# A change to a kernel

A Trainium2 kernel in raw Bass. Each change is traced through the code before it is run; then its result is given, and at the end why.

## The inputs

From the reference program:

~~~python
D_MODEL = 1024
BATCH = 1
SEQ = 512
DEPTH = 2
N_MIXERS = 2
N_HGRN_LAYERS = (DEPTH + 1) // 2
N_ATTN_LAYERS = DEPTH // 2
HGRN_EXPAND = 128
HGRN_HEADS = D_MODEL // HGRN_EXPAND
HGRN_KEY_DIM = HGRN_EXPAND
HGRN_VAL_DIM = D_MODEL // HGRN_HEADS
HGRN_QK_WIDTH = HGRN_HEADS * HGRN_KEY_DIM
HGRN_V_WIDTH = HGRN_HEADS * HGRN_VAL_DIM
HGRN_IN_WIDTH = 2 * HGRN_QK_WIDTH + 2 * HGRN_V_WIDTH
HGRN_CHUNK = 64
ATTN_HEAD_DIM = 128
DILATED_GROUPS = ((128, 1), (512, 4), (2048, 16))
HEADS_PER_GROUP = 4
N_GROUPS = len(DILATED_GROUPS)
ATTN_HEADS = HEADS_PER_GROUP * N_GROUPS
ATTN_WIDTH = ATTN_HEADS * ATTN_HEAD_DIM
ROPE_THETA = 10000.0
D_FF = ((8 * D_MODEL // 3 + 255) // 256) * 256
NORM_EPS = 1e-6
DEPTH_2 = 1
D_RNN = D_MODEL
RG_HEADS = 4
RG_BLOCK = D_RNN // RG_HEADS
RG_C = 8.0
CONV4_WIDTH = 4
D_CONV = D_MODEL
CONV3_WIDTH = 3
D_FF_2 = ((8 * D_MODEL + 3 * 256 - 1) // (3 * 256)) * 256
PLE_DIM = 256
EPS = 1e-6
W_IN = sum(IN_SPLITS)
_drawn_inputs = setup_inputs
def setup_inputs(seed=0):
    out = dict(first_inputs(seed))
    for name, value in second_inputs(seed + 1).items():
        if name != "x":
            out[name + "_2"] = value
    return out
def setup_inputs(seed=0):
    import zlib
    import numpy as np
    out = dict(_drawn_inputs(seed))
    spreads = {}
    factors = {'hgrn_out_norm': 3.08,
     'b_rg_r_2': 61.482,
     'b_rg_i_2': 32.893,
     'g_ple_2': 7.301,
     'norm_ffn': 3.586,
     'attn_w_qkv': 3.229,
     'attn_w_out': 3.226}
    for name, (base, spread) in spreads.items():
        noise = np.random.default_rng([zlib.crc32(name.encode()), seed]).standard_normal(out[name].shape)
        drawn = base * np.exp(spread * noise) if base else spread * noise
        out[name] = __import__('jax').numpy.asarray(drawn.astype(out[name].dtype))
    for name, factor in factors.items():
        out[name] = (out[name] * factor).astype(out[name].dtype)
    return out
~~~

## The kernel

This version passes the check below. Parts that the changes do not touch are left out, as marked.

~~~python
from contextlib import ExitStack
import numpy as np
import concourse.bass as bass
from concourse import mybir
F32 = mybir.dt.float32
F32R = mybir.dt.float32r
U8 = mybir.dt.uint8
ALU = mybir.AluOpType
ACT = mybir.ActivationFunctionType
AX_X = mybir.AxisListType.X
P = 128
S = 512
# ... lines 13 to 16 left out
TT = S // P
# ... lines 18 to 23 left out
LEVELS = (64, 32, 16, 8, 4, 2, 1)
# ... lines 25 to 66 left out
GRP = group_plan()
PAIRS = HG // 2
STEPS = len(LEVELS) + 1
# ... lines 70 to 88 left out
    def step(self, ins):
        ins.then_inc(self.sem, 1)
        self.k += 1
    def settle(self):
        self.eng.wait_ge(self.sem, self.now())
    def link(self, ins):
        self.step(ins)
        self.settle()
    def enter(self, i, per):
        self.base += self.k
        self.k, self.i, self.per = 0, i, per
    def leave(self, n):
        assert self.k == self.per, f"{self.k} steps in the body, {self.per} stated"
        self.base += self.per * n
        self.k, self.i = 0, None
FIRST_CUTS = (0, 2, 4, KC)
def build(nc, wall, x_t, p_t, vecs_d, ident_d, cs_d, lmask_d, amask_d, sel_d, out_t):
    with ExitStack() as ctx:
        UNIT = 4 * S
        def sb(name, shape, dt=F32):
            return ctx.enter_context(nc.sbuf_tensor(name, shape, dt))
        def sem(name):
            return ctx.enter_context(nc.semaphore(name))
        h = sb("h", [P, KC, S])
        raw = sb("raw", [P, 2, PANEL])
        w_hi = sb("w_hi", [P, 2, PANEL], F32R)
        w_lo = sb("w_lo", [P, 2, PANEL], F32R)
        sq = sb("sq", [P, 2, S])
        region = {"un": (nc.sbuf_base + 31) // 32 * 32}
        un = sb("un", [P, 2, S])
        ssq = sb("ssq", [P, S])
        region["ssq2"] = (nc.sbuf_base + 31) // 32 * 32
        ssq2 = sb("ssq2", [P, S])
        rstd2 = sb("rstd2", [P, S])
        rstd = sb("rstd", [P, S])
        rcol = sb("rcol", [P, 2 * TT])
        ones = sb("ones", [P, P])
        ident = sb("ident", [P, P])
        vecs = sb("vecs", [P, V_ALL])
        eps = sb("eps", [P, 1])
        lb = sb("lb", [P, 6, KC])
        spl = sb("spl", [P, 6, KC])
        lmask = sb("lmask", [P, len(LEVELS) + 1, P], U8)
        amask = sb("amask", [P, 4, P])
        sel = sb("sel", [GH, GH, P])
        mst = sb("mst", [P, AH, TT])
        lst = sb("lst", [P, AH, TT])
        cols = sb("cols", [P, 8, TT])
        k_endt, state = (t[:, 0:3 * P].rearrange("p (c d) -> p c d", d=P) for t in (ssq, ssq2))
        sb("pad", [P, 16])
        region["u"] = (nc.sbuf_base + 31) // 32 * 32
        sb("region_u", [P, 2 * KC * S])
        region["a"] = (nc.sbuf_base + 31) // 32 * 32
        sb("region_a", [P, 2 * FT * S])
        def place(name, where, unit, shape, dt=F32):
            return nc.alloc_sbuf_tensor_at(name, shape, dt, offset=region[where] + int(unit * UNIT))
        u_hi = place("u_hi", "u", 0, [P, KC, S], F32R)
        u_lo = place("u_lo", "u", KC, [P, KC, S], F32R)
        act_hi = place("act_hi", "a", 0, [P, FT, S], F32R)
        act_lo = place("act_lo", "a", FT, [P, FT, S], F32R)
        o_hi = place("o_hi", "a", 0, [P, HG, S], F32R)
        forget = place("forget", "a", 6, [P, 2 * S])
        o_lo = place("o_lo", "a", 8, [P, HG, S], F32R)
        query = place("query", "a", 14, [P, 2 * S])
        q_dec = [place(f"q_dec{e}", "a", 16 + 2 * e, [P, 2 * S]) for e in range(2)]
        key = [place(f"key{e}", "a", 20 + 2 * e, [P, 2 * S]) for e in range(2)]
# ... lines 155 to 161 stand in the diff
        o_raw = place("o_raw", "a", 0, [P, AH, S])
        ao_hi = place("ao_hi", "a", 12, [P, AH, S], F32R)
        ao_lo = place("ao_lo", "a", 24, [P, AH, S], F32R)
        cs = place("cs", "a", 36, [P, 2, S])
        rot = place("rot", "a", 38, [P, 2, S])
        s_ab = [place("s_a", "a", 40, [P, TT, P]), place("s_b", "a", 41, [P, TT, P])]
        pt_a = place("pt_a", "a", 42, [P, TT, P])
        pt_b = place("pt_b", "a", 43, [P, TT, P])
        mrow = place("mrow", "a", 12, [GH, 3, S])
        lrow = place("lrow", "a", 12, [GH, 3, S])
        erow = place("erow", "a", 36, [GH, 3, S])
        trow = place("trow", "a", 39, [GH, S])
        x4 = place("x4", "a", 0, [P, KC, S])
        x4_hi = place("x4_hi", "a", 8, [P, KC, S], F32R)
        x4_lo = place("x4_lo", "a", 16, [P, KC, S], F32R)
        rr = place("rr", "a", 24, [P, KC, S])
        cc = place("cc", "a", 32, [P, KC, S])
        m2 = place("m2", "a", 8, [P, KC, S])
        m_hi = place("m_hi", "a", 8, [P, KC, S], F32R)
        m_lo = place("m_lo", "a", 16, [P, KC, S], F32R)
        asq = place("asq", "a", 40, [P, 2, S])
        gel = place("gel", "a", 42, [P, 2, S])
        side = place("side", "a", 0, [P, KC, S])
        sgate = place("sgate", "a", 8, [P, KC, S])
        sq8 = place("sq8", "a", 16, [P, KC, S])
        p_hi = place("p_hi", "ssq2", 0, [P, 2, S], F32R)
        p_lo = place("p_lo", "un", 0, [P, 2, S], F32R)
        PB = [ctx.enter_context(nc.psum_tensor(f"bank{i}", [P, S], F32)) for i in range(8)]
        MS = PB[4]
        def pair(g):
            return PB[2 * (g % 2)], PB[2 * (g % 2) + 1]
        def token_bank(n_th, t):
            return PB[6 + t] if n_th == 0 and t < 2 else PB[t]
        raw_loaded = [sem("raw_loaded0"), sem("raw_loaded1")]
        x_loaded = [sem(f"x_loaded{j}") for j in range(KC // 2)]
        vecs_loaded = sem("vecs_loaded")
        p_loaded = sem("p_loaded")
        const_loaded = sem("const_loaded")
        cs_loaded = sem("cs_loaded")
        out_stored = sem("out_stored")
        hi_ready = sem("hi_ready")
        lo_ready = sem("lo_ready")
        panel_done = sem("panel_done")
        group_free = sem("group_free")
        consts_ready = sem("consts_ready")
        waits_apart = sem("waits_apart")
        act_chain = sem("act_chain")
        dve_chain = sem("dve_chain")
        masks_ready = sem("masks_ready")
        h_ready = sem("h_ready")
        sq_ready = sem("sq_ready")
        sum_added = sem("sum_added")
        ms_ready = sem("ms_ready")
        rstd_ready = sem("rstd_ready")
        gains_joined = sem("gains_joined")
        first_loaded = [sem(f"first_loaded{n}") for n in range(len(FIRST_CUTS) - 1)]
        x0_loaded = sem("x0_loaded")
        first_hi = sem("first_hi")
        uhi_ready = sem("uhi_ready")
        u_ready = sem("u_ready")
        sgin_ready = sem("sgin_ready")
        sg_ready = sem("sg_ready")
        r4_ready = sem("r4_ready")
        t5_ready = sem("t5_ready")
        r5_ready = sem("r5_ready")
        fin_ready = sem("fin_ready")
# ... lines 228 to 239 left out
        lev_done = sem("lev_done")
        lev_free = sem("lev_free")
# ... lines 242 to 256 left out
        qk_ready = sem("qk_ready")
        s_done = sem("s_done")
        max_ready = sem("max_ready")
        p_ready = sem("p_ready")
        pt_done = sem("pt_done")
        pt_ready = sem("pt_ready")
        pv_done = sem("pv_done")
        oraw_ready = sem("oraw_ready")
        mrows_done = sem("mrows_done")
        mrow_ready = sem("mrow_ready")
        sums_ready = sem("sums_ready")
        lrows_done = sem("lrows_done")
        lrow_ready = sem("lrow_ready")
        row_diff = sem("row_diff")
        row_exp = sem("row_exp")
        row_sum = sem("row_sum")
        row_inv = sem("row_inv")
        fac_ready = sem("fac_ready")
        fac_done = sem("fac_done")
        prod_ready = sem("prod_ready")
        aohi_ready = sem("aohi_ready")
        ao_ready = sem("ao_ready")
        rx_scaled = sem("rx_scaled")
        rx_tapped = sem("rx_tapped")
        x4_made = sem("x4_made")
        x4_upper = sem("x4_upper")
        merged_ready = sem("merged_ready")
        mhi_ready = sem("mhi_ready")
        x4_ready = sem("x4_ready")
        decay_ready = sem("decay_ready")
        m2_ready = sem("m2_ready")
        mult_ready = sem("mult_ready")
        ig_ready = sem("ig_ready")
        xi_ready = sem("xi_ready")
        sgc_ready = sem("sgc_ready")
        gel_ready = sem("gel_ready")
        mg_ready = sem("mg_ready")
        lam_exp = sem("lam_exp")
        lb_exp = sem("lb_exp")
        lb_in = sem("lb_in")
        pf_ready = sem("pf_ready")
        sgate_ready = sem("sgate_ready")
        gate_done = sem("gate_done")
        side_done = sem("side_done")
        gained = sem("gained")
        last_half = sem("last_half")
        rstd_out = sem("rstd_out")
        out_ready = sem("out_ready")
        out_ready_pool = sem("out_ready_pool")
        def wait_apart(eng, s, value):
            eng.wait_ge(s, value)
            eng.sem_inc(waits_apart, 1)
        def vec(first, j):
            return vecs[:, first + j:first + j + 1]
        def vec_i(first, i, step, s):
            return vecs[:, bass.ds(i * step + (first + s), 1)]
        def span_of(l):
            return 1 << (l - 1)
        def decay_at(p, l):
            m = span_of(l)
            if m == 1:
                return forget[:]
            at = 2 * S - 4 * S // m
            return decay[p % 2][:, at:at + 2 * S // m]
        def halves_of(t, l):
# ... lines 322 to 327 stand in the diff
            return t[:, :, 0:1].to_broadcast(to), t[:, :, 1:2].to_broadcast(to)
        def tail_bank(hd):
            return PB[5] if hd == HG - 1 else PB[7]
        def root_bank(hd):
            return PB[6] if hd == HG - 1 else MS
        def root_of(hd):
            return rstd if hd == HG - 1 else rstd2
        def keys_turned(hd):
            t = decay[0][:, 0:3 * P].rearrange("p (c d) -> p c d", d=P)
            return t if hd == HG - 1 else k_endt
        def states_of(hd):
            t = decay[0][:, S:S + 3 * P].rearrange("p (c d) -> p c d", d=P)
            return t if hd == HG - 1 else state
        def score_bank(hd):
            return PB[5] if hd < GH else PB[5 + hd % 2]
        def turn_bank(hd):
            return PB[7] if hd < GH or hd % 2 == 0 else MS
        def weigh_bank(hd):
            return PB[7] if hd < GH else PB[(4, 5, 6, 7, 2, 3, 2, 3)[hd - GH]]
        def factor_bank(hd):
            return PB[(5, 6, 7, 4)[hd % 4]]
        def scores_of(hd):
            return s_ab[0 if hd < GH else hd % 2]
        def turned_scores(hd):
            return pt_a[:] if hd < GH else aqk[:, AH + hd, :].rearrange("p (n c) -> p n c", c=P)
        def rows_of(bank, g):
            src = bank[0:GH, :]
            return src.rearrange("p (r a) -> p r a", r=TT) if g else src
        def row_out(t, g):
            return by_four(t[:, g, :]) if g else t[:, g, :]
        def by_four(t):
            return t.rearrange("p (a r) -> p r a", r=TT)
        def rx_banks(t):
            return [PB[n] for n in ((0, 1), (2, 3), (6, 7), (4, 5))[t]]
        block = ctx.enter_context(nc.Block())
        @block.sync
        def _(sp):
            def load_panels(a, b):
                n = (b - a) // 2
                with sp.Fori(0, n) as i:
                    for s in range(2):
                        sp.wait_ge(lo_ready, i * 2 + (a + s - 1))
                        sp.dma_start(raw[:, (a + s) % 2, :], wall[i * 2 + (a + s)]).then_inc(raw_loaded[(a + s) % 2], 16)
                if (b - a) % 2:
                    sp.wait_ge(lo_ready, b - 2)
                    sp.dma_start(raw[:, (b - 1) % 2, :], wall[b - 1]).then_inc(raw_loaded[(b - 1) % 2], 16)
            x_v = x_t.rearrange("(k p) s -> p k s", p=P)
            def first_weights(n):
                a, b = FIRST_CUTS[n], FIRST_CUTS[n + 1]
                sp.dma_start(raw[:, 0, a * HALF:b * HALF], wall[MIX[0]][:, a * HALF:b * HALF])\
                    .then_inc(first_loaded[n], 16)
            first_weights(0)
            sp.dma_start(h[:, 0, :], x_v[:, 0, :]).then_inc(x0_loaded, 16)
            sp.dma_start(vecs[:], vecs_d).then_inc(vecs_loaded, 16)
            sp.dma_start(h[:, 1, :], x_v[:, 1, :]).then_inc(x_loaded[0], 16)
            first_weights(1)
            for j in range(1, KC // 2):
                sp.dma_start(h[:, 2 * j:2 * j + 2, :], x_v[:, 2 * j:2 * j + 2, :]).then_inc(x_loaded[j], 16)
                if j == 1:
                    first_weights(2)
            sp.dma_start(raw[:, 1, :], wall[MIX[1]]).then_inc(raw_loaded[1], 16)
            sp.dma_start(ident[:], ident_d).then_inc(const_loaded, 16)
            sp.dma_start(amask[:], amask_d).then_inc(const_loaded, 16)
            sp.dma_start(lmask_f[:], lmask_d).then_inc(const_loaded, 16)
            sp.dma_start(sel[:], sel_d).then_inc(const_loaded, 16)
# ... lines 393 to 414 left out
        def _(pool):
# ... lines 416 to 439 left out
            def decays(p):
# ... lines 441 to 443 left out
                for l in range(2, STEPS + 1):
                    if l > 2:
                        pool.wait_ge(decay_made, (STEPS - 1) * p + l - 2)
                    t = decay_at(p, l - 1).rearrange("p (n two) -> p n two", two=2)
                    nc.gpsimd.tensor_tensor(decay_at(p, l), t[:, :, 0], t[:, :, 1], ALU.mult).then_inc(decay_made, 1)
            def fold_keys(p, l):
                pool.wait_ge(lev_done, 2 * STEPS * p + 2 * l + 2)
                if l > 1:
                    pool.wait_ge(decay_made, (STEPS - 1) * p + l - 1)
                low = halves_of(key[p % 2], l)[0]
# ... lines 454 to 468 left out
            for p in range(PAIRS):
# ... lines 470 to 484 left out
                else:
                    for l in range(3, STEPS):
# ... lines 487 to 493 left out
        def _(act):
# ... lines 495 to 528 left out
            def norm_scale(m):
# ... lines 530 to 539 left out
                if m in (0, 2):
                    ch.step(af(c, PB[5][:, 0:2 * TT if m == 2 else TT], ACT.Ln, bias=eps[:, 0:1], scale=1.0 / DM))
# ... lines 542 to 630 left out
            def tail(hd, step):
                if step == 0:
                    keys_by_token(hd)
                elif step == 2:
                    head_squares(hd)
                elif step == 3:
                    root(hd)
            for p in range(PAIRS):
                if p:
                    conv(7 + 3 * p)
                for l in range(STEPS):
# ... lines 642 to 678 left out
            def halves(g, t):
                for c in range(2):
                    bank = pair(GRP[f"a{g}"] + t)[c]
                    act.wait_ge(qk_ready, 4 * g + t)
                    af(rot[0:64, c, :], bank[64:128, :], ACT.Copy)
                    af(rot[64:128, c, :], bank[0:64, :], ACT.Copy).then_inc(rot_ready, 1)
            def values(g, c):
                act.wait_ge(tok_done, TT * (2 + g) + c + 1)
                k = (TT if g else 0) + c
                ins = af(av[:, g, c, :], PB[c][:], ACT.Copy, scale=rcol[:, k:k + 1])
# ... lines 689 to 851 left out
        def _(dve):
# ... lines 853 to 908 left out
            dve.wait_ge(vecs_loaded, 16)
            for j in range(KC):
                lower(0, j)
            row = [vecs[:, V_LB + KC * k:V_LB + KC * (k + 1)] for k in range(3)]
            lam = vecs[:, V_LAM:V_LAM + KC]
            ch.link(tt(lb[:, 3, :], row[0], row[1], ALU.max))
            ch.link(tt(lb[:, 3, :], lb[:, 3, :], row[2], ALU.max))
            for k in range(3):
                ins = tt(lb[:, k, :], row[k], lb[:, 3, :], ALU.subtract)
            ins.then_inc(lb_in, 1)
            ch.link(ts(spl[:, 2, :], lam, -1.0, None, ALU.mult))
            ch.link(ts(spl[:, 0, :], spl[:, 2, :], 0.0, None, ALU.max))
            tt(spl[:, 1, :], lam, spl[:, 2, :], ALU.min).then_inc(lb_in, 1)
            for j in range(KC):
                sums(0, j)
            twin = vecs[:, GAIN[TWIN] + KC:GAIN[TWIN] + 2 * KC]
            tt(twin, vecs[:, GAIN[TWIN]:GAIN[TWIN] + KC], twin, ALU.mult).then_inc(gains_joined, 1)
            dve.wait_ge(lb_exp, 1)
            ch.link(tt(lb[:, 3, :], lb[:, 0, :], lb[:, 1, :], ALU.add))
            ch.link(tt(lb[:, 3, :], lb[:, 3, :], lb[:, 2, :], ALU.add))
            ch.link(nc.vector.reciprocal(lb[:, 4, :], lb[:, 3, :]))
            ch.link(tt(lb[:, 0, :], lb[:, 0, :], lb[:, 4, :], ALU.mult))
            ch.link(ts(lb[:, 1, :], lb[:, 0, :], -1.0, 1.0, ALU.mult, ALU.add))
            dve.wait_ge(rstd_ready, 1)
            def both_scaled(n, t, ready, before):
                for c in range(2):
                    ins = tt(t[:, c * S:(c + 1) * S], pair(n)[c][:], rstd[:], ALU.mult)
                ins.then_inc(ready, 1)
                dve.wait_ge(ready, before + 1)
                dve.sem_inc(group_free, 1)
            def forget_in(p):
                dve.wait_ge(panel_done, at_f(p) + 1)
                if p:
                    dve.wait_ge(kend_ready, (STEPS - 1) * (p - 1) + 1)
                    dve.wait_ge(decay_made, (STEPS - 1) * (p - 1) + 1)
                both_scaled(at_f(p), forget, fin_ready, p)
            def forgets(p):
                dve.wait_ge(fsig_ready, p + 1)
                for a in range(2):
                    t = forget[:, a * S:(a + 1) * S]
                    ins = ts(t, t, lb[:, 1, 2 * p + a:2 * p + a + 1], lb[:, 0, 2 * p + a:2 * p + a + 1], ALU.mult, ALU.add)
                ins.then_inc(forget_ready, 1)
            def keys(p):
                dve.wait_ge(forget_ready, p + 1)
                if p > 1:
                    dve.wait_ge(ket_done, 2 * p - 2)
                ts(key[p % 2][:], forget[:], -1.0, 1.0, ALU.mult, ALU.add).then_inc(key_ready, 1)
            def query_in(p):
                dve.wait_ge(panel_done, at_q(p) + 1)
                if p:
                    dve.wait_ge(lev_done, 2 * STEPS * (p - 1) + 2)
                both_scaled(at_q(p), query, qin_ready, p)
            def first_decay(p):
                dve.wait_ge(query_ready, p + 1)
                if p > 1:
                    dve.wait_ge(o_done, 2 * p - 2)
                tt(q_dec[p % 2][:], query[:], forget[:], ALU.mult).then_inc(qdec_ready, 1)
            def fold_queries(p, l):
                dve.wait_ge(lev_done, 2 * STEPS * p + 2 * l + 2)
                dve.wait_ge(qdec_ready, STEPS * p + l)
                if l > 1:
                    dve.wait_ge(decay_made, (STEPS - 1) * p + l - 1)
                high = halves_of(q_dec[p % 2], l)[1]
                tt(high, high, ends_of(p, l)[0], ALU.mult).then_inc(qdec_ready, 1)
            def gate_in(p):
# ... lines 974 to 991 stand in the diff
                dve.wait_ge(kv_done, hd + 1)
                dve.wait_ge(decay_made, (STEPS - 1) * (hd // 2 + 1))
                if hd:
                    dve.wait_ge(o_done, hd)
                ch.link(cp(to[:, 0, :], bank[:, 0:P]))
                for c in range(1, 3):
                    ins = stt(to[:, c, :], to[:, c - 1, :], ends[:, c:c + 1], bank[:, c * P:(c + 1) * P],
                              ALU.mult, ALU.add)
                    if c == 1:
                        ch.link(ins)
                ins.then_inc(states_ready, 1)
            def head_out(hd):
                dve.wait_ge(orstd_ready, hd + 1)
                stt(un[:, 0, :], tail_bank(hd)[:], vec(V_HG, 0), root_of(hd)[:], ALU.mult, ALU.mult).then_inc(on_ready, 1)
                dve.wait_ge(on_ready, hd + 1)
                dve.wait_ge(gate_ready, hd // 2 + 1)
                ch.link(tt(un[:, 1, :], un[:, 0, :], gate[:, hd % 4, :], ALU.mult))
                ch.link(cp(o_hi[:, hd, :], un[:, 1, :]))
                tt(o_lo[:, hd, :], un[:, 1, :], o_hi[:, hd, :].bitcast(F32), ALU.subtract).then_inc(oh_ready, 1)
            def tail(hd, step):
                if step == 1:
                    chunk_states(hd)
                elif step == 3:
                    head_out(hd)
            forget_in(0)
            query_in(0)
            forgets(0)
            keys(0)
            first_decay(0)
            dve.wait_ge(lam_exp, 1)
            ch.link(ts(spl[:, 2, :], spl[:, 1, :], 2.0, None, ALU.add))
            ch.link(nc.vector.reciprocal(spl[:, 3, :], spl[:, 2, :]))
            ch.link(tt(spl[:, 1, :], spl[:, 1, :], spl[:, 3, :], ALU.mult))
            ch.link(tt(spl[:, 2, :], spl[:, 1, :], spl[:, 1, :], ALU.mult))
            ch.link(ts(spl[:, 3, :], spl[:, 2, :], 1.0 / 19, 1.0 / 17, ALU.mult, ALU.add))
            for k in (15, 13, 11, 9, 7, 5, 3, 1):
                ch.link(tt(spl[:, 3, :], spl[:, 3, :], spl[:, 2, :], ALU.mult))
                ch.link(ts(spl[:, 3, :], spl[:, 3, :], 1.0 / k, None, ALU.add))
            ch.link(tt(spl[:, 3, :], spl[:, 3, :], spl[:, 1, :], ALU.mult))
            ch.link(stt(spl[:, 0, :], spl[:, 3, :], 2.0, spl[:, 0, :], ALU.mult, ALU.add))
            ch.link(ts(spl[:, 0, :], spl[:, 0, :], RG_C, None, ALU.mult))
            ts(spl[:, 4, :], spl[:, 0, :], -1.0, None, ALU.mult)
            ts(spl[:, 5, :], spl[:, 0, :], -2.0, None, ALU.mult)
            dve.wait_ge(const_loaded, 64)
            cp(lmask[:], lmask_f[:]).then_inc(masks_ready, 1)
            dve.wait_ge(masks_ready, 1)
            for p in range(PAIRS):
# ... lines 1039 to 1048 stand in the diff
                        if l == 2:
                            forget_in(p + 1)
                        elif l == 3:
                            forgets(p + 1)
                        elif l == 5:
                            keys(p + 1)
                            query_in(p + 1)
                        elif l == 7:
                            first_decay(p + 1)
            gate_in(PAIRS - 1)
            chunk_states(HG - 2)
            chunk_states(HG - 1)
            head_out(HG - 2)
            head_out(HG - 1)
            residual(PAN["hgrn_out"], GRP["hgrn_out"], 1, 0, 1)
            ffn(0, 1, 1)
            def rotate(g, t):
                grp = GRP[f"a{g}"] + t
                for c in range(2):
                    j = (t // 2) * AH + GH * g + 2 * (t % 2) + c
                    dve.wait_ge(rot_ready, 2 * (4 * g + t) + c + 1)
                    ch.step(tt(un[:, c, :], pair(grp)[c][:], cs[:, 0, :], ALU.mult))
                    ch.link(tt(rot[:, c, :], rot[:, c, :], cs[:, 1, :], ALU.mult))
                    ins = tt(aqk[:, j, :], un[:, c, :], rot[:, c, :], ALU.add)
                ins.then_inc(qk_ready, 1)
                dve.wait_ge(qk_ready, 4 * g + t + 1)
                dve.sem_inc(group_free, 1)
            def spread(k, n=TT):
                return amask[:, k:k + 1, :].to_broadcast([P, n, P])
            def maxima(hd):
                r = 4 * (hd % 2)
                s_h = scores_of(hd)
                dve.wait_ge(s_done, hd + 1)
                bank = score_bank(hd)[:].rearrange("p (n c) -> p n c", c=P)
                ch.step(tt(s_h[:], bank, spread(0 if hd < 2 * GH else 2), ALU.add))
                if hd < GH:
                    prev = PB[6][:, P:S].rearrange("p (n c) -> p n c", c=P)
                    ch.step(tt(s_ab[1][:, 1:TT, :], prev, spread(1, TT - 1), ALU.add))
                ch.settle()
                ch.step(nc.vector.tensor_reduce(cols[:, r, :], s_h[:], AX_X, ALU.max))
                if hd < GH:
                    ch.link(nc.vector.tensor_reduce(cols[:, r + 3, 1:TT], s_ab[1][:, 1:TT, :], AX_X, ALU.max))
                    ch.step(tt(cols[:, r, 1:TT], cols[:, r, 1:TT], cols[:, r + 3, 1:TT], ALU.max))
                ch.settle()
                cp(mst[:, hd, :], cols[:, r, :])
                ts(cols[:, r + 1, :], cols[:, r, :], -ATT_SCALE, None, ALU.mult).then_inc(max_ready, 1)
            def head_sums(hd):
                r = 4 * (hd % 2)
                dve.wait_ge(p_ready, hd + 1)
                ch.link(cp(lst[:, hd, :], cols[:, r + 2, :]))
                if hd < GH:
                    ch.link(tt(lst[:, hd, 1:TT], cols[:, r + 2, 1:TT], cols[:, r + 3, 1:TT], ALU.add))
            def attended(hd):
                dve.wait_ge(pv_done, hd + 1)
                cp(o_raw[:, hd, :], weigh_bank(hd)[:]).then_inc(oraw_ready, 1)
            dve.wait_ge(cs_loaded, 16)
            dve.wait_ge(rstd_ready, 3)
            for a in range(2):
                ins = tt(cs[:, a, :], cs[:, a, :], rstd[:], ALU.mult)
            ch.link(ins)
            for t in range(4):
                rotate(0, t)
            for g in (1, 2):
                for t in range(4):
                    hd = 4 * (g - 1) + t
                    rotate(g, t)
# ... lines 1115 to 1127 left out
            for g in range(3):
                ch.step(ts(row_out(mrow, g), rows_of(PB[5 + g], g), ATT_SCALE, None, ALU.mult))
# ... lines 1130 to 1141 left out
            for g in range(3):
                tt(row_out(lrow, g), rows_of(PB[5 + g], g), row_out(erow, g), ALU.mult).then_inc(lrow_ready, 1)
# ... lines 1144 to 1167 left out
            tt(sq[:, 0, :], sq[:, 0, :], PB[5][:], ALU.mult).then_inc(t5_ready, 1)
# ... lines 1169 to 1300 left out
        def _(pe):
            def mm(out, lhsT, rhs, start=True, stop=True):
                return nc.tensor.matmul(out, lhsT, rhs, start=start, stop=stop, skip_group_check=True)
            def at(c, i, step):
                return c if i is None else i * step + c
            def panel(p, g, x_hi, x_lo, i=None, pstep=2, gstep=2, ks=tuple(range(KC)), first=True, last=True,
# ... lines 1307 to 1313 left out
                for n, k in enumerate(ks):
# ... lines 1315 to 1318 left out
                    for c in range(2):
                        mm(banks[c][:], w[0][:, n, c * P:(c + 1) * P], x_hi[:, k, :], first and n == 0, False)
                        mm(banks[c][:], w[0][:, n, c * P:(c + 1) * P], x_lo[:, k, :], False, False)
# ... lines 1322 to 1324 left out
                for c in range(2):
                    for n, k in enumerate(ks):
                        ins = mm(banks[c][:], w[1][:, n, c * P:(c + 1) * P], x_hi[:, k, :], False,
# ... lines 1328 to 1331 left out
            def first_panel():
                w = [t[:, 0, :].rearrange("p (k c) -> p k c", c=HALF) for t in (w_hi, w_lo)]
                pe.wait_ge(group_free, 1)
                for k in range(KC):
                    if k in FIRST_CUTS:
                        pe.wait_ge(first_hi, FIRST_CUTS.index(k) + 1)
                    pe.wait_ge(u_ready, k + 1)
                    for c in range(2):
                        mm(pair(0)[c][:], w[0][:, k, c * P:(c + 1) * P], u_hi[:, k, :], k == 0, False)
                        mm(pair(0)[c][:], w[0][:, k, c * P:(c + 1) * P], u_lo[:, k, :], False, False)
                pe.wait_ge(lo_ready, 1)
                for c in range(2):
                    for k in range(KC):
                        ins = mm(pair(0)[c][:], w[1][:, k, c * P:(c + 1) * P], u_hi[:, k, :], False, k == KC - 1)
# ... lines 1346 to 1367 left out
            def by_tokens(p0, g, n_th, tile_of, beside=None):
                for s in range(2):
# ... lines 1370 to 1373 left out
                    for t in range(TT):
                        if s == 0 and t % 2 == 0 and (n_th or t):
                            pe.wait_ge(group_free, g + t // 2 + 1)
                        for n in range(4):
                            k = 4 * s + n
                            for a, (x, v) in enumerate(((u_hi, w[0]), (u_lo, w[0]), (u_hi, w[1]))):
                                ins = mm(token_bank(n_th, t)[:], tile_of(x[:, k, :], t), v[:, n, :], k == 0 and a == 0,
                                         k == KC - 1 and a == 2)
                        if s:
                            ins.then_inc(tok_done, 1)
                        if (s, t) == (0, TT - 1):
                            ins.then_inc(panel_done, 1)
                        elif t == TT - 1:
                            pe.wait_ge(tok_done, TT * (n_th + 1))
                            pe.sem_inc(panel_done, 1)
                        if beside:
                            beside(s, t)
            def norm(m):
                if m == 7:
                    pe.wait_ge(sum_added, SQ0[m] + KC - 2)
                    mm(MS[:], ones[:], ssq[:], True, False)
                    for j in (KC - 2, KC - 1):
                        pe.wait_ge(sq_ready, SQ0[m] + j + 1)
                        ins = mm(MS[:], ones[:], sq8[:, j, :], False, j == KC - 1)
                    ins.then_inc(ms_ready, 1)
                    return
                pe.wait_ge(sum_added, SQ0[m] + (2 * KC if m == TWIN else KC))
                ins = mm(MS[:], ones[:], ssq[:])
                if m == TWIN:
                    ins = mm(PB[5][:], ones[:], ssq2[:])
                if m in (0, 2):
                    for t in range(TT):
                        ins = mm(PB[5][:, t:t + 1], near(ssq, t), ones[:, 0:1])
                if m == 2:
                    for t in range(TT):
                        ins = mm(PB[5][:, TT + t:TT + t + 1], far(ssq, t), ones[:, 0:1])
                ins.then_inc(ms_ready, 1)
            def near(t, n):
                return t[:, n * P:(n + 1) * P]
            def far(t, n):
                return t[:, n::TT]
            def ffn(f, m):
                project(f"up{f}", FT, u_hi, u_lo, m)
                residual(f"down{f}", act_hi, act_lo, (0, 8, 16, FT), (act_ready, FT * f))
            pe.sem_inc(group_free, 2)
            pe.wait_ge(consts_ready, 1)
            for _ in range(34):
                ins = mm(PB[7][:, 0:P], ones[:], ones[:])
            first_panel()
            panel(1, 1, u_hi, u_lo, m=0, norm_at=KC)
            for t in range(2):
                by_tokens(2 + 2 * t, 2 + 2 * t, t, near)
            def k_step(n, k, x_hi, x_lo):
                w = [t[:, n % 2, :].rearrange("p (k c) -> p k c", c=HALF) for t in (w_hi, w_lo)]
                if k == 0:
                    pe.wait_ge(lo_ready, n + 1)
                    pe.wait_ge(group_free, n + 1)
                for c in range(2):
                    for a, (v, x) in enumerate(((w[0], x_hi), (w[0], x_lo), (w[1], x_hi))):
                        ins = mm(pair(n)[c][:], v[:, k, c * P:(c + 1) * P], x[:, k, :], k == 0 and a == 0,
                                 k == KC - 1 and a == 2)
                if k == KC - 1:
                    ins.then_inc(panel_done, 1)
            def out_step(n, k):
                pe.wait_ge(oh_ready, k + 1)
                k_step(n, k, o_hi, o_lo)
            def level(p, l, a):
                n = 2 * STEPS * p + 2 * l + a
                q = query if l == 0 else q_dec[p % 2]
                if a == 0 and l == 0:
                    pe.wait_ge(query_ready, p + 1)
                    pe.wait_ge(key_ready, p + 1)
                elif a == 0:
# ... lines 1447 to 1456 stand in the diff
                if hd:
                    pe.wait_ge(on_ready, hd if hd < HG - 1 else hd - 1)
                for c in range(TT - 1):
                    ins = nc.tensor.transpose(near(tail_bank(hd), c), near(key[hd // 2 % 2], TT * (hd % 2) + c), ident[:])
                ins.then_inc(ket_done, 1)
            def chunk_states(hd):
                pe.wait_ge(ket_ready, hd + 1)
                for c in range(TT - 1):
                    ins = mm(near(tail_bank(hd), c), keys_turned(hd)[:, c, :], near(val[:, c, :], hd))
                ins.then_inc(kv_done, 1)
            def outputs(hd):
                pe.wait_ge(states_ready, hd + 1)
                pe.wait_ge(qdec_ready, STEPS * (hd // 2 + 1))
                pe.wait_ge(lev_free, 2 * STEPS * (hd // 2 + 1))
                bank = tail_bank(hd)
                for c in range(TT):
                    ins = mm(near(bank, c), near(val[:, c, :], hd), near(scores[hd % 4], c), True, c == 0)
                    if c:
                        ins = mm(near(bank, c), states_of(hd)[:, c - 1, :], near(q_dec[hd // 2 % 2], TT * (hd % 2) + c),
                                 False, True)
                ins.then_inc(o_done, 1)
            def mean_squares(hd):
                pe.wait_ge(osq_ready, hd + 1)
                if hd:
                    pe.wait_ge(orstd_ready, hd if hd < HG - 1 else hd - 1)
                mm(root_bank(hd)[:], ones[:], sq[:, hd % 2, :]).then_inc(oms_done, 1)
            def tail(hd, step):
                if step == 0:
                    keys_by_token(hd)
                elif step == 1:
                    chunk_states(hd)
                elif step == 2:
                    outputs(hd)
                else:
                    mean_squares(hd)
            pe.wait_ge(const_loaded, 64)
            for p in range(PAIRS):
                for l in range(STEPS):
                    level(p, l, 0)
                    level(p, l, 1)
                    if p:
                        tail(2 * p - 2 + l // 4, l % 4)
                    if p < PAIRS - 1:
                        for k in range(3 * l, 3 * l + 3):
                            k_step(6 + 3 * p + k // KC, k % KC, u_hi, u_lo)
                    else:
                        k_step(HOUT - 1, l, u_hi, u_lo)
            keys_by_token(HG - 2)
            keys_by_token(HG - 1)
            for k in range(4):
                out_step(HOUT, k)
            chunk_states(HG - 2)
            chunk_states(HG - 1)
            out_step(HOUT, 4)
            out_step(HOUT, 5)
            outputs(HG - 2)
            outputs(HG - 1)
            for k in range(4):
                out_step(HOUT + 1, k)
            mean_squares(HG - 2)
            mean_squares(HG - 1)
            for k in range(4, 6):
                out_step(HOUT + 1, k)
            for n in range(HOUT, HOUT + 2):
                for k in range(6, KC):
# ... lines 1522 to 1525 left out
            def score(hd):
                tile_of = far if hd >= GH else near
# ... lines 1528 to 1531 left out
                for n in range(TT):
                    ins = mm(near(score_bank(hd), n), tile_of(q, n), tile_of(k, n))
                    if hd < GH and n:
                        ins = mm(near(PB[6], n), near(q, n), near(k, n - 1))
                ins.then_inc(s_done, 1)
            def turn(hd):
# ... lines 1538 to 1540 left out
                elif hd:
                    pe.wait_ge(pt_ready, hd - 1)
                for n in range(TT):
                    ins = nc.tensor.transpose(near(turn_bank(hd), n), scores_of(hd)[:, n, :], ident[:])
                    if hd < GH and n:
                        ins = nc.tensor.transpose(near(MS, n), s_ab[1][:, n, :], ident[:])
                ins.then_inc(pt_done, 1)
            def weigh(hd):
                g, c = hd // GH, (hd % GH) * P
                bank = weigh_bank(hd)
                pe.wait_ge(v_ready, g + 1)
                pe.wait_ge(pt_ready, hd + 1)
                for n in range(TT):
                    ins = mm(near(bank, n), av[:, g, n, c:c + P], turned_scores(hd)[:, n, :], True, g > 0 or n == 0)
                    if g == 0 and n:
                        ins = mm(near(bank, n), av[:, g, n - 1, c:c + P], pt_b[:, n, :], False, True)
                ins.then_inc(pv_done, 1)
            def rows(src, done):
                for g in range(3):
                    for n in range(TT):
                        ins = nc.tensor.transpose(PB[5 + g][0:GH, n * P:(n + 1) * P],
                                                  src[:, GH * g:GH * (g + 1), n], ident[:])
                ins.then_inc(done, 1)
            def factor(hd):
# ... lines 1565 to 1569 left out
                mm(factor_bank(hd)[:], sel[:, hd % GH, :], erow[:, hd // GH, :]).then_inc(fac_done, 1)
            project("a0", 4, u_hi, u_lo, 2)
            by_tokens(PAN["a0"] + 4, GRP["a0"] + 4, 2, near)
# ... lines 1573 to 1585 left out
            def beside_v1(s, t):
# ... lines 1587 to 1590 left out
                elif (s, t) == (1, 1):
                    turn(8)
                elif (s, t) == (1, 2):
# ... lines 1594 to 1596 left out
            def beside_v2(s, t):
# ... lines 1598 to 1601 left out
                elif (s, t) == (0, 2):
# ... lines 1603 to 1605 left out
                elif (s, t) == (0, 3):
# ... lines 1607 to 1609 left out
                elif (s, t) == (1, 0):
# ... lines 1611 to 1642 left out
            for s in range(2):
# ... lines 1644 to 1646 left out
                for q in range(4):
# ... lines 1648 to 1650 left out
                    for c in range(2):
                        for n in range(2):
                            k = 2 * q + n
                            for a, (v, x) in enumerate(((w[0], x4_hi), (w[0], x4_lo), (w[1], x4_hi))):
                                ins = mm(pair(g)[c][:], v[:, k, c * P:(c + 1) * P], x[:, k, :],
# ... lines 1656 to 1667 left out
            for q in range(4):
                g = GRP["ple"] + q
                pe.wait_ge(group_free, g + 1)
                for c in range(2):
                    j = 2 * q + c
                    for k in range(2):
                        for a, (v, x) in enumerate(((w[0], p_hi), (w[0], p_lo), (w[1], p_hi))):
                            ins = mm(pair(g)[c][:], v[:, k, j * P:(j + 1) * P], x[:, k, :],
# ... lines 1676 to 1729 left out
def _constants():
# ... lines 1731 to 1735 left out
    lm = [(a // (2 * m) == b // (2 * m)) & (a % (2 * m) < m) & (b % (2 * m) >= m) for m in LEVELS]
    lmask = np.stack([*lm, a == b], axis=1).astype(np.float32)
# ... lines 1738 to 1742 left out
    return np.eye(P, dtype=np.float32), cs.astype(np.float32), lmask, amask.astype(np.float32), sel
def kernel(**inputs):
# ... lines 1745 to 1747 left out
    ident, cs, lmask, amask, sel = _constants()
    arrays = {
        "wall": _panels(i), "x_t": np.ascontiguousarray(i["x"][0].T), "p_t": np.ascontiguousarray(i["p_2"][0, 0].T),
        "vecs_in": np.ascontiguousarray(_vecs(i)), "ident_in": ident, "cs_in": cs, "lmask_in": lmask,
# ... lines 1752 to 1760 left out
~~~

## The check

Each version is built for the chip and then run in the instruction-level simulator with its race detector on. The run must end, and the outputs must be finite and agree with the reference within bounds. A version can fail by a data race, a semaphore race, a deadlock, NaN or inf, wrong values, a read of memory that it has not written, or a refusal by the build. The simulator fills memory that was never written with NaN and refuses most reads of bytes that still belong to an earlier tile. The race detector takes semaphore waits and drains, with what follows from them, as order. Queue order serves between TensorE's matmuls and transposes, except in the row-tile case below; on another engine it does not order a compute instruction's write after an earlier compute instruction's read, whatever the distance. It also counts as data races, when nothing orders them, two engines on one PSUM bank and 32-partition quadrant, reads included; two matmuls from different row tiles of one tiling mode into one bank and quadrant; and two Pool instructions in which different Q7 cores both read or both write the same 16 partitions, the cores being counted from each operand's start partition. A wait on an engine's compute instruction covers its earlier compute instructions. Most reads of SBUF or PSUM bytes last written under another tensor's name are refused, padding included.

## Change 1, to the kernel above

~~~diff
--- before.py
+++ after.py
@@ -155,7 +155,8 @@
         decay = [place(f"decay{e}", "a", 24 + 2 * e, [P, 2 * S]) for e in range(2)]
         val = place("val", "a", 28, [P, TT, DM])
         gate = place("gate", "a", 36, [P, 4, S])
-        scores = [place(f"scores{n}", "a", 40 + n, [P, S]) for n in range(4)]
+        scores_of_pair = [place(f"score_pair{e}", "a", 40 + 2 * e, [P, 2 * S]) for e in range(2)]
+        scores = [scores_of_pair[n // 2][:, (n % 2) * S:(n % 2 + 1) * S] for n in range(4)]
         lmask_f = place("lmask_f", "a", 41, [P, len(LEVELS) + 1, P])
         aqk = place("aqk", "a", 0, [P, 2 * AH, S])
         av = place("av", "a", 24, [P, 3, TT, S])
@@ -322,6 +323,15 @@
             m = span_of(l)
             b = t.rearrange("p (n c) -> p n c", c=2 * m)
             return b[:, :, 0:m], b[:, :, m:2 * m]
+        def later_half(t, l):
+            m = span_of(l)
+            return t.rearrange("p (a n c) -> p a n c", a=2 * TT, c=2 * m)[:, :, :, m:2 * m]
+        def level_mask(l):
+            m = span_of(l)
+            t = lmask[:, LEVELS.index(m), :].rearrange("p (a n c) -> p a n c", a=1, c=2 * m)[:, :, :, m:2 * m]
+            return t.to_broadcast([P, 2 * TT, P // (2 * m), m])
+        def level_bank(l):
+            return PB[5 + l % 2]
         def ends_of(p, l):
             t = decay_at(p, l).rearrange("p (n two) -> p n two", two=2)
             to = [P, S // span_of(l), span_of(l)]
@@ -974,18 +984,20 @@
                 n = at_g(p)
                 dve.wait_ge(panel_done, n + 1)
                 both_scaled(n, gate[:, 2 * p % 4:2 * p % 4 + 2, :].rearrange("p c s -> p (c s)"), gin_ready, p)
-            def take_level(p, l, a):
-                n = 2 * STEPS * p + 2 * l + a
+            def take_products(p, a):
+                n = 2 * STEPS * p + a
                 dve.wait_ge(lev_done, n + 1)
                 bank = PB[5 + a][:].rearrange("p (n c) -> p n c", c=P)
                 s3 = scores[(2 * p + a) % 4][:].rearrange("p (n c) -> p n c", c=P)
-                if l == 0:
-                    ins = tt(s3, bank, ident[:].rearrange("p (n c) -> p n c", n=1).to_broadcast([P, TT, P]), ALU.mult)
-                else:
-                    k = LEVELS.index(span_of(l))
-                    dve.wait_ge(lev_free, n - 1)
-                    ins = nc.vector.copy_predicated(s3, lmask[:, k:k + 1, :].to_broadcast([P, TT, P]), bank)
-                ins.then_inc(lev_free, 1)
+                tt(s3, bank, ident[:].rearrange("p (n c) -> p n c", n=1).to_broadcast([P, TT, P]), ALU.mult)\
+                    .then_inc(lev_free, 1)
+            def take_level(p, l):
+                n = 2 * STEPS * p + 2 * l
+                dve.wait_ge(lev_done, n + 2)
+                dve.wait_ge(lev_free, n)
+                bank = level_bank(l)[:].rearrange("p (a n c) -> p a n c", a=2 * TT, c=span_of(l))
+                nc.vector.copy_predicated(later_half(scores_of_pair[p % 2][:], l), level_mask(l), bank)\
+                    .then_inc(lev_free, 2)
             def chunk_states(hd):
                 bank, to = tail_bank(hd), states_of(hd)
                 ends = decay_at(hd // 2, STEPS)[:, (hd % 2) * TT:(hd % 2 + 1) * TT]
@@ -1039,10 +1051,12 @@
                 for l in range(STEPS):
                     if p and l == 0:
                         gate_in(p - 1)
-                    take_level(p, l, 0)
-                    take_level(p, l, 1)
-                    if l:
+                    if l == 0:
+                        take_products(p, 0)
+                        take_products(p, 1)
+                    else:
                         fold_queries(p, l)
+                        take_level(p, l)
                     if p:
                         tail(2 * p - 2 + l // 4, l % 4)
                     if p < PAIRS - 1:
@@ -1447,10 +1461,17 @@
                     pe.wait_ge(qdec_ready, STEPS * p + l)
                     if l > 1:
                         pe.wait_ge(kend_ready, (STEPS - 1) * p + l - 1)
-                if n >= 2:
-                    pe.wait_ge(lev_free, n - 1)
+                if a == 0:
+                    if l == 0 and p or l == 1:
+                        pe.wait_ge(lev_free, 2 * STEPS * p + 2 * l)
+                    elif l > 2:
+                        pe.wait_ge(lev_free, 2 * STEPS * p + 2 * l - 2)
                 for c in range(TT * a, TT * a + TT):
-                    ins = mm(near(PB[5 + a], c - TT * a), near(key[p % 2], c), near(q, c))
+                    if l == 0:
+                        ins = mm(near(PB[5 + a], c - TT * a), near(key[p % 2], c), near(q, c))
+                    else:
+                        ins = mm(level_bank(l)[:, c * P // 2:(c + 1) * P // 2], near(key[p % 2], c),
+                                 halves_of(near(q, c), l)[1])
                 ins.then_inc(lev_done, 1)
             def keys_by_token(hd):
                 pe.wait_ge(kend_ready, (STEPS - 1) * (hd // 2 + 1))
~~~

### Trace

1. The hunks, in order.
- Hunk 1: `scores` becomes four views of two tensors `score_pair0/1`, `[P, 2*S]`, at units 40 and 42 of region a.
- Hunk 2: new helpers `later_half`, `level_mask`, `level_bank(l) = PB[5 + l % 2]`.
- Hunk 3: VectorE `take_level` splits into `take_products` (level 0) and one `copy_predicated` per level, `lev_free` +2.
- Hunk 4: the VectorE loop runs `fold_queries` before `take_level`.
- Hunk 5: TensorE `level` gets new `lev_free` waits; for l ≥ 1 both heads write one bank, 64 columns per chunk.

2. Space and names. `UNIT = 4 * S` = 2048 bytes. Each pair tensor takes 4096 bytes: units 40–41 and 42–43, the same four units as before. `lmask_f` at unit 41 is 8·128·4 = 4096 bytes, units 41–42. VectorE reads it in `cp(lmask[:], lmask_f[:])` and then passes `dve.wait_ge(masks_ready, 1)` before any scores write. `take_products(p, a)` writes all 512 columns of `scores[(2p+a) % 4]`, which is half a of `score_pair{p % 2}`. Both halves are written under the new name before `outputs` reads them.

3. Shapes. STEPS = 8, TT = 4, m = `span_of(l)` = 1, 2, …, 64 for l = 1..7.
- `later_half`: 1024 = 8·n·2m, so n = 64/m; shape `[P, 8, 64/m, m]`.
- `level_mask`: 128 = 1·n·2m, broadcast to `[P, 8, 128/(2m), m]`; equal.
- bank: 512 = 8·n·m, n = 64/m; equal.
- l = 1 gives `[P,8,64,1]`, l = 7 gives `[P,8,1,64]`.
- Matmul: `halves_of(near(q, c), l)[1]` is `[P, 64/m, m]`, 64 columns; the output `c*64:(c+1)*64`, c = 0..7, fills 512 columns, one bank.

All three operands have three free dims; the Trainium skill, "SBUF — State Buffer", describes operands as a 4-D layout with partitions from dim 0, and warns against later steps that leave the row. The largest step here is 128 elements within the row. The copy has one PSUM input, and mask and destination both start at partition 0. Whether the builder takes a two-dim strided moving operand the Trainium skill does not say; `far` shows only one strided dim.

4. Values. The mask has `b % (2 * m) >= m`, so it selects only later-half columns; the dropped columns were never copied. Chunk c = 4a + chunk sits at columns c·128 of both `q_dec` and the pair tensor, and (n, j) order agrees on all three operands. Every matmul has `start=True, stop=True`; the Trainium skill, "PSUM — Partial Sum Buffer", says the start flag clears bits and not data, so eight blocks in one bank survive. All 512 columns are written before the copy, since `lev_done ≥ n + 2` counts a = 1.

5. Counts. `lev_free` per pair: 1 + 1 + 7·2 = 16 = 2·STEPS. After `take_level(p, l)` it is 16p + 2l + 2. All increments come from VectorE, and each waited value is even and is reached exactly: 16p + 2l after level l−1. `outputs` waits `2 * STEPS * (hd // 2 + 1)` = 16p + 16, reached by level 7. `lev_done` still takes 16 increments per pair. In `take_level`, `lev_free ≥ n` orders the copy after both products (l = 1, value 2) or after the previous copy.

6. Banks, TensorE write after VectorE read, pair p = 0.
- l = 0 writes PB5 and PB6; no wait, as before for n < 2.
- l = 1 writes PB6; waits `lev_free ≥ 2`, both products read. Closed.
- l = 2 writes PB5; neither branch holds. Last reader: `take_products(0, 0)`, covered by the wait for 2 that TensorE passed at l = 1.
- l = 3 writes PB6; waits 4, `take_level(0, 1)`, the last reader of PB6.
- l = 4 writes PB5; waits 6, level 2. l = 7 writes PB6; waits 12, level 5.
- p = 1, l = 0 writes PB5 and PB6; waits 16, level 7, which covers level 6 on PB5.

a = 1 follows a = 0 on TensorE behind the same waits. While VectorE reads level l−1's bank, TensorE writes the other bank.

7. Does the reorder break `fold_queries`? It waits `lev_done ≥ 16p + 2l + 2`, so both matmul groups have read `q_dec`, and `qdec_ready ≥ 8p + l`. The next level waits `qdec_ready ≥ 8p + l + 1`. Unchanged. No cycle: level l needs fold l−1 and take l−2 (level 1 needs both products of level 0), each needing only earlier levels.

8. What did the removed `lev_free ≥ n − 1` wait also order? Before, that wait told level (p, l) of VectorE up to `take_level(p, l−1)`. Now for l ≥ 2 it learns up to `fold_queries(p, l−1)` through `qdec_ready`, which precedes that take directly. Only the take of level l−1 drops out, and it touches the scores and the other bank. In the opposite direction VectorE waits the same `lev_done` values at the same places.

9. Scores overwritten while TensorE still reads them? `take_products(p, a)` writes the buffer read by `outputs(2p−4+a)`, issued in pair p−1 at l = 2 and l = 6. It waits `lev_done ≥ 16p + a + 1`, a later TensorE increment, and a wait on an engine's compute instruction covers its earlier compute instructions. For p = 2: value 33, after `outputs(0)` and `outputs(1)`.

10. Last pair, banks reused. With four pairs assumed from eight heads, `keys_by_token(7)` transposes into `tail_bank(7)` = PB5 right after level 7. PB5's last reader is `take_level(3, 6)`, `lev_free` = 62. TensorE's last `lev_free` wait was 48 + 14 − 2 = 60, which is level 5. Is level 6's read unordered? The printed waits are `kend_ready ≥ 28` and `on_ready ≥ 6`. `on_ready` reaches 6 in `head_out(5)`. VectorE runs `tail(2p − 2 + l // 4, l % 4)`; at p = 3, l = 7 that is `tail(5, 3)` = `head_out(5)`, after `take_level(3, 6)` and `take_level(3, 7)` on the same engine. The wait `hd - 1` = 6 therefore covers both copies. Closed.

11. PB6 as `root_bank(7)`: `mean_squares(7)` follows `outputs(7)`, which waited `lev_free ≥ 64`. VectorE `chunk_states(7)` reads PB5 after `kv_done`. The first level's banks against the earlier norm and token users are unchanged at l = 0. The ScalarE and Pool loops are partly left out; the diff leaves the counts of `lev_done` and `kend_ready` as they were.

12. Weighing. No step reached a race, a cycle, an unwritten read or a changed value. The riskiest new access is the level-2 write to PB5 without its own wait, closed by `pe.wait_ge(lev_free, 2 * STEPS * p + 2 * l)` at l = 1; next is the PB5 transpose of step 10, closed by the `on_ready` wait. The open point is the builder's acceptance of the new operand shapes in step 3. The version is expected to pass.

Verdict before the run: it passes the check (chance of passing: 82 in 100).

### Result

The version passed the check.

## Why change 1 passed

A near version read memory that it had not written, or went out of bounds:

~~~text
RuntimeError: Attempt to read data for sbuf tensor scores0_65 (id: 48) accessed memory that's potentially conflicting with
  - score_pair0_69 (line 144, 
~~~

From that version to this one:

~~~diff
--- before.py
+++ after.py
@@ -156,6 +156,6 @@
         val = place("val", "a", 28, [P, TT, DM])
         gate = place("gate", "a", 36, [P, 4, S])
-        scores = [place(f"scores{n}", "a", 40 + n, [P, S]) for n in range(4)]
         scores_of_pair = [place(f"score_pair{e}", "a", 40 + 2 * e, [P, 2 * S]) for e in range(2)]
+        scores = [scores_of_pair[n // 2][:, (n % 2) * S:(n % 2 + 1) * S] for n in range(4)]
         lmask_f = place("lmask_f", "a", 41, [P, len(LEVELS) + 1, P])
         aqk = place("aqk", "a", 0, [P, 2 * AH, S])
~~~

The weakest place was the name under which the scores bytes are written and read. The checker's rule is stated in the check: most reads of bytes last written under another tensor's name are refused. After the change, `copy_predicated(later_half(scores_of_pair[p % 2][:], l), level_mask(l), bank)` writes through `score_pair{e}`, while `take_products` writes and `outputs` reads through `scores[...]`.

The line `scores = [scores_of_pair[n // 2][:, (n % 2) * S:(n % 2 + 1) * S] for n in range(4)]` makes those four objects views of the pair tensors. All three accesses then carry one name.

The near version kept `place(f"scores{n}", "a", 40 + n, [P, S])` beside `score_pair{e}` at `40 + 2 * e`. `scores0` covers unit 40 and `score_pair0` covers units 40 and 41. The message names that pair: a read of `scores0_65` conflicting with `score_pair0_69`. It does not name the reading instruction. That is likely the matmul in `outputs(0)` on `near(scores[hd % 4], c)`, after the level copies wrote later-half columns under the pair name.

The kernel before the change held the same `scores{n}` line, and there every writer used `scores[...]`. The addresses agree in both versions, so the refusal concerns names. Nothing was run on a chip.

The trace in hindsight. Step 2 decided it: both halves are written under `score_pair{p % 2}` before `outputs` reads them. One sentence is inexact, without effect on the verdict: step 8 says VectorE waits the same `lev_done` values at the same places, but for l ≥ 1 the old wait for 16p + 2l + 1 is gone and only 16p + 2l + 2 is awaited, which orders no less. The result settles step 3's doubt: the builder accepts the strided moving operand and the three-free-dim `copy_predicated`. It also shows no race at steps 6 and 10, in the simulator. Step 10 assumed four pairs, since `HG` is left out; step 11 uses the same numbers, while step 9's counts rest on `STEPS` and need only that pair 2 exists. Step 10's `tail(5, 3)` = `head_out(5)` follows from the printed loop. Step 11 rested partly on left-out ScalarE and Pool lines.

To carry over. When a change places a wider SBUF tensor over bytes that older placed tensors already cover, list every writer and reader of those bytes. Check that each read uses the name of the last write, which holds here because the narrow objects are slices of the wide tensor.
